# A change to a kernel

A Trainium2 kernel in Tile for eight cores. Each change is traced through the code before it is run; then its result is given, and at the end why.

## The inputs

From the reference program:

~~~python
D_MODEL = 1024
BATCH = 1
SEQ = 512
DEPTH = 1
GRID_W = 64
N_MEM = 256
D_HYENA = 512
HYENA_GROUPS = 8
HYENA_ORDER = 2
SHORT_CONV = 3
FILTER_BANDS = 16
FILTER_EMB = 1 + 2 * FILTER_BANDS
FILTER_FF = 64
DECAY_TARGET = 1e-2
FAST_DECAY_PCT = 0.3
SLOW_DECAY_PCT = 1.5
N_Q_HEADS = 8
N_KV_HEADS = 2
HEAD_DIM = 64
D_ATTN = N_Q_HEADS * HEAD_DIM
D_KV = N_KV_HEADS * HEAD_DIM
Q_BLOCK = 128
ROPE_THETA = 10000.0
D_MIX = D_HYENA + D_ATTN
D_IN = (HYENA_ORDER + 1) * D_HYENA + D_ATTN + 2 * D_KV
MEM_HEADS = 4
MEM_HEAD_DIM = 128
D_MEM_ATTN = MEM_HEADS * MEM_HEAD_DIM
N_GROUPS = 4
EXPERTS_PER_GROUP = 4
N_EXPERTS = N_GROUPS * EXPERTS_PER_GROUP
TOP_K = 2
D_EXPERT = 512
EPS = 1e-6
kernel_name = 'hybrid_hyena_gqa_hmoe_encoder'
~~~

The reference program's inputs, by name, type and shape, before any split over the cores:

~~~text
x: bfloat16 [1, 512, 1024]
mem: bfloat16 [1, 256, 1024]
norm_mix: bfloat16 [1, 1024]
w_in: bfloat16 [1, 1024, 2304]
hyena_short_w: bfloat16 [1, 3, 1536]
hyena_short_b: bfloat16 [1, 1536]
filt_w1: bfloat16 [1, 33, 64]
filt_b1: bfloat16 [1, 64]
filt_w2: bfloat16 [1, 64, 64]
filt_b2: bfloat16 [1, 64]
filt_w3: bfloat16 [1, 64, 2048]
filt_sin_freq: bfloat16 [1, 2, 64]
hyena_skip: bfloat16 [1, 2, 512]
attn_q_norm: bfloat16 [1, 64]
attn_k_norm: bfloat16 [1, 64]
out_norm_hyena: bfloat16 [1, 512]
out_norm_attn: bfloat16 [1, 512]
w_out: bfloat16 [1, 1024, 1024]
norm_xattn: bfloat16 [1, 1024]
norm_mem: bfloat16 [1, 1024]
w_q_mem: bfloat16 [1, 1024, 512]
w_k_mem: bfloat16 [1, 1024, 512]
w_v_mem: bfloat16 [1, 1024, 512]
mem_q_norm: bfloat16 [1, 128]
mem_k_norm: bfloat16 [1, 128]
w_o_mem: bfloat16 [1, 512, 1024]
norm_moe: bfloat16 [1, 1024]
w_router_grp: bfloat16 [1, 1024, 4]
b_router_grp: bfloat16 [1, 4]
w_router_exp: bfloat16 [1, 1024, 16]
b_router_exp: bfloat16 [1, 16]
w_gate: bfloat16 [1, 16, 1024, 512]
w_up: bfloat16 [1, 16, 1024, 512]
w_down: bfloat16 [1, 16, 512, 1024]
~~~

## The kernel

This version passes the check below. Parts that the changes do not touch are left out, as marked.

~~~python
import math
import ml_dtypes
import numpy as np
import concourse.bass as bass
from concourse import mybir
ALU = mybir.AluOpType
AF = mybir.ActivationFunctionType
AX = mybir.AxisListType
F32 = mybir.dt.float32
BF = mybir.dt.bfloat16
F16 = mybir.dt.float16
GROUPS = [list(range(8))]
EPS = 1e-6
L = 512
# ... lines 15 to 24 left out
        "w_gate": (None, c8, None, None),
        "w_up": (None, c8, None, None),
        "w_down": (None, c8, None, None),
    }
def _tables():
    t = np.arange(L, dtype=np.float64)
    th = np.pi * (2 * t + 1) / 1024.0
# ... lines 32 to 48 stand in the diff
    inv = 10000.0 ** (-np.arange(16) / 16.0)
    cs, sn = [], []
    for pos in (row, col):
        a = pos[:, None] * inv[None]
# ... lines 53 to 59 stand in the diff
    p = np.arange(128) % 16
    sel = (np.arange(4)[None, :, None] * 16 + p[:, None, None] == np.arange(64)[None, None, :]).reshape(128, 256)
    misc = np.concatenate([rope, upper], 1).astype(np.float32)
    miscb = np.concatenate([iota, sel], 1).astype(ml_dtypes.bfloat16)
    return tabf.reshape(128, -1), tabi.reshape(128, -1), zf, dec, misc, miscb, np.eye(128, dtype=np.float32)
def kernel(tc, ins, outs):
    nc = tc.nc
    V, A, P, PE, SY = nc.vector, nc.scalar, nc.gpsimd, nc.tensor, nc.sync
    tabf_np, tabi_np, zf_np, dec_np, misc_np, miscb_np, eye_np = _tables()
    tabf_d = nc.inline_tensor(tabf_np, name="tabf")
    tabi_d = nc.inline_tensor(tabi_np, name="tabi")
# ... lines 71 to 75 left out
    I = {k: v[0] for k, v in ins.items()}
    pid = SY.partition_id()
    with (
        tc.tile_pool(name="sb", bufs=1) as sb,
        tc.tile_pool(name="psum", bufs=8, space=bass.MemoryType.PSUM) as pp,
    ):
# ... lines 82 to 85 left out
        def bank(shape, dt=F32):
            return pp.tile(shape, dt, tag="b", name=nm("pb"))
        def mm(out, lhsT, rhs, start=True, stop=True):
            PE.matmul(out, lhsT, rhs, start=start, stop=stop)
        def tt(out, a, b, op=ALU.mult, eng=None):
            (eng or V).tensor_tensor(out=out, in0=a, in1=b, op=op)
        def stt(out, a, s, b, op0, op1):
            V.scalar_tensor_tensor(out=out, in0=a, scalar=s, in1=b, op0=op0, op1=op1)
        def split(hi, lo, src):
            A.activation(hi, src, AF.Copy)
            tt(lo, src, hi, ALU.subtract)
        def rsq(pool, ss, scale, n, p=128, bias=None):
            ln = pool.tile([p, n], F32, name=nm("ln"))
            r = pool.tile([p, n], F32, name=nm("rs"))
            A.activation(ln[:], ss, AF.Ln, scale=scale, bias=(bias if bias is not None else eps[0:p, :]))
            A.activation(r[:], ln[:], AF.Exp, scale=-0.5)
            return r
        junk = sb.tile([128, 512], BF, name="junk")
        P.memset(junk[:], 0.0)
# ... lines 105 to 115 stand in the diff
        wo = sb.tile([128, 8, 1024], BF, name="wo")
        wq = sb.tile([128, 8, 512], BF, name="wq")
        wom = sb.tile([128, 4, 1024], BF, name="wom")
        wgs = [sb.tile([128, 8, 512], BF, name="wg0")]
        wus = [sb.tile([128, 8, 512], BF, name="wu0")]
        misc = sb.tile([128, 640], F32, name="misc")
        miscb = sb.tile([128, 384], BF, name="miscb")
# ... lines 123 to 125 left out
        identf = sb.tile([128, 128], F32, name="identf")
        identb = sb.tile([128, 128], BF, name="identb")
        onesf = sb.tile([128, 128], F32, name="onesf")
        cra = sb.tile([32, 128], BF, name="cra")
        crb = sb.tile([32, 128], BF, name="crb")
        cols = sb.tile([128, 64], F32, name="cols")
# ... lines 132 to 134 left out
        xoT = sb.tile([128, 8, 64], BF, name="xoT")
        kva = sb.tile([128, 8, 4, 128], F16, name="kva")
        V.memset(cra[:], 0.0)
        V.memset(onesf[:], 1.0)
        V.memset(crb[:], 0.0)
        V.memset(eps[:], EPS)
        V.memset(zero1[:], 0.0)
# ... lines 142 to 153 stand in the diff
            SY.dma_start(cra[11:12, :].rearrange("t (j c) -> t j c", j=2), sbv[:, 0:2, bass.ds(pid * 64, 64)])
            SY.dma_start(cra[12:15, 0:64], swv[:, 2, bass.ds(pid * 64, 64)])
            SY.dma_start(cra[15:16, 0:64], sbv[:, 2, bass.ds(pid * 64, 64)])
            zf = fa((33, 512))
            A.dma_start(zf[:], zf_d[:])
            w1b = pa.tile([33, 64], BF, name="w1b")
            A.dma_start(w1b[:], I["filt_w1"])
            w2b = pa.tile([64, 64], BF, name="w2b")
            A.dma_start(cra[16:18, 0:64], I["filt_sin_freq"])
            tc.keep_in_program_order(P.dma_start(cra[0:8, :], I["norm_mix"].rearrange("(k p) -> k p", p=128)))
            tc.keep_in_program_order(P.dma_start(cra[18:19, 0:64], I["filt_b1"].unsqueeze(0)))
            tc.keep_in_program_order(P.dma_start(cra[19:20, 0:64], I["filt_b2"].unsqueeze(0)))
            tc.keep_in_program_order(P.dma_start(w2b[:], I["filt_w2"]))
            win = pa.tile([128, 8, 384], BF, tag="t8b", bufs=1, name="win")
            wv = I["w_in"].rearrange("(k p) n -> p k n", p=128)
            for j in range(4):
                SY.dma_start(win[:, :, j * 64:(j + 1) * 64], wv[:, :, bass.ds(pid * 64 + 512 * j, 64)])
            for j in range(2):
                SY.dma_start(win[:, :, 256 + j * 64:320 + j * 64], wv[:, :, bass.ds((pid // 4) * 64 + 2048 + 128 * j, 64)])
            for j, n in enumerate(("norm_xattn", "norm_mem", "norm_moe")):
                P.dma_start(crb[j * 8:8 + j * 8, :], I[n].rearrange("(k p) -> k p", p=128))
# ... lines 175 to 183 stand in the diff
            SY.dma_start(xo[:], I["x"][bass.ds(pid * 64, 64), :])
            gqk = pa.tile([128, 128], BF, name="gqk")
            P.dma_start(gqk[:, 0:64], I["attn_q_norm"].partition_broadcast(128))
            P.dma_start(gqk[:, 64:128], I["attn_k_norm"].partition_broadcast(128))
            skb = pa.tile([128, 2, 64], BF, name="skb")
            P.dma_start(skb[:], I["hyena_skip"].partition_broadcast(128))
            gmk = pa.tile([128, 128], BF, name="gmk")
            P.dma_start(gmk[:], I["mem_k_norm"].partition_broadcast(128))
            P.dma_start(rb[:, 0:4], I["b_router_grp"].partition_broadcast(64))
# ... lines 193 to 202 stand in the diff
            SY.dma_start(miscb[:], miscb_d[:])
            for j in range(2):
                SY.dma_start(tabi[:, j], tiv[:, j])
            mt = pa.tile([128, 1024], BF, name="mt")
            SY.dma_start(mt[:], I["mem"])
            wkv = pa.tile([128, 8, 256], BF, name="wkv")
            SY.dma_start(wkv[:, :, 0:128], I["w_k_mem"].rearrange("(k p) n -> p k n", p=128))
            SY.dma_start(wkv[:, :, 128:256], I["w_v_mem"].rearrange("(k p) n -> p k n", p=128))
            wov = I["w_out"].rearrange("(h r p) n -> h p r n", h=2, p=64)
            for h in range(2):
                SY.dma_start(wo[h * 64:(h + 1) * 64], wov[h])
            SY.dma_start(wq[:], I["w_q_mem"].rearrange("(k p) n -> p k n", p=128))
            SY.dma_start(wom[:], I["w_o_mem"].rearrange("(k p) n -> p k n", p=128))
            SY.dma_start(wgs[0][:], I["w_gate"][0].rearrange("(k p) n -> p k n", p=128))
            SY.dma_start(wus[0][:], I["w_up"][0].rearrange("(k p) n -> p k n", p=128))
            ET = mybir.EngineType
            order = tc.manual_schedule(engines={ET.PE, ET.Activation, ET.DVE})
            order.__enter__()
# ... lines 221 to 227 stand in the diff
                mm(fp[:], wmat[:], prev[:])
                return fp
            def sin_arg(j, fp):
                arg = fa((64, 512))
                A.activation(arg[:], fp[:], AF.Identity, scale=cols[0:64, 16 + j:17 + j], bias=fb[:, j:j + 1])
                return arg
            def sin_range(arg):
                n = fa((64, 512))
                V.tensor_scalar(out=n[:], in0=arg[:], scalar1=1.0 / (2 * math.pi), scalar2=MAGIC, op0=ALU.mult, op1=ALU.add)
                V.tensor_scalar(out=n[:], in0=n[:], scalar1=-MAGIC, scalar2=None, op0=ALU.add)
                stt(arg[:], n[:], -2 * math.pi, arg[:], ALU.mult, ALU.add)
                V.tensor_scalar(out=arg[:], in0=arg[:], scalar1=3.1415925, scalar2=-3.1415925, op0=ALU.min, op1=ALU.max)
            def sin_act(arg):
                act = fa((64, 512))
# ... lines 242 to 244 left out
            V.tensor_copy(identb[:], identf[:])
            fp1 = bank([64, 512])
            warm(fp1[:], 8)
            mm(fp1[:], w1f[:], zf[:])
            V.tensor_copy(w2f[:], w2b[:])
            ss = pa.tile([128, 4], F32, name="ss")
            scr = pa.tile([128, 1024], F32, tag="t4", bufs=2, name="scr")
            xT = pa.tile([128, 8, 512], BF, tag="xT", bufs=1, name="xT")
            def x_square(a):
                A.activation(scr[:], xt[:, a], AF.Square, accum_out=ss[:, a:a + 1])
            def x_transpose(kk):
                tp = bank([128, 2, 512], BF)
                for a in range(4):
                    for k2 in range(2):
                        k = 2 * kk + k2
                        PE.transpose(tp[:, k2, a * 128:(a + 1) * 128], xt[:, a, k * 128:(k + 1) * 128], identb[:])
                return tp
            def x_square_v(a):
                V.scalar_tensor_tensor(out=scr_v[:], in0=xt[:, a], scalar=1.0, in1=xt[:, a], op0=ALU.mult, op1=ALU.mult, accum_out=ss[:, a:a + 1])
            scr_v = pa.tile([128, 1024], F32, tag="t4", bufs=2, name="scr_v")
# ... lines 265 to 269 left out
            PE.transpose(cps[:], cra[:], identb[0:32, 0:32])
            V.tensor_copy(cols[:, 0:32], cps[:])
            tt(fb[:], cols[0:64, 16:18], cols[0:64, 18:20])
# ... lines 273 to 276 left out
            A.activation(xT[:, 0:2, :], xts[0][:], AF.Copy)
            A.activation(xT[:, 2:4, :], xts[1][:], AF.Copy)
# ... lines 279 to 282 left out
            wh = pa.tile([128, 8, 384], BF, tag="twh", bufs=1, name="wh")
            wl = pa.tile([128, 8, 384], BF, tag="twl", bufs=1, name="wl")
            def w_hi(k):
                A.activation(wh[:, k], win[:, k], AF.Copy, scale=cols[:, k:k + 1])
            def w_lo(k):
                stt(wl[:, k], win[:, k], cols[:, k:k + 1], wh[:, k], ALU.mult, ALU.subtract)
# ... lines 289 to 296 left out
                if k == 5:
                    sin_range(arg2)
                w_lo(k)
            def gated(ps, c0, c1, k):
                mm(ps[:], wh[:, k, c0:c1], xT[:, k, :], start=(k == 0), stop=False)
                mm(ps[:], wl[:, k, c0:c1], xT[:, k, :], start=False, stop=(k == 7))
            for k in range(5):
# ... lines 304 to 312 stand in the diff
            fd = pa.tile([128, 4, 2, 2, 64], F32, name="fd")
# ... lines 314 to 320 stand in the diff
            V.memset(fd[0:1, 0, :, 1, :], 0.0)
            for k in range(5, 8):
                gated(pvg, 0, 128, k)
            rbp = bank([128, 512])
            for a in range(4):
                mm(rbp[:, a * 128:(a + 1) * 128], onesf[:], diag[:, a])
            rstdB = pa.tile([128, 512], F32, name="rstdB")
            A.activation(rstdB[:], rbp[:], AF.Copy)
            for k in range(5, 8):
                gated(pg2, 128, 192, k)
            qkv = pa.tile([128, 4, 192], F32, name="qkv")
            def attn_project(a):
# ... lines 333 to 336 left out
                A.activation(qkv[:, a], qp[:], AF.Copy, scale=rstd[:, a:a + 1])
            attn_project(0)
            fs = pa.tile([128, 2, 4, 128], F32, tag="t4", bufs=2, name="fs")
            fshl = pa.tile([128, 2, 2, 4, 128], F16, tag="t8a", bufs=1, name="fshl")
            fsh, fsl = fshl[:, 0], fshl[:, 1]
            fab = pa.tile([128, 4, 256], F32, tag="t4", bufs=2, name="fab")
            for j, op in enumerate((ALU.add, ALU.subtract)):
                tt(fs[:, j].rearrange("p a (o c) -> p a o c", o=2), fd[:, :, :, 0], fd[:, :, :, 1], op, eng=(V if j == 0 else P))
            uvg = fa()
            tt(uvg[:], pvg[:], rstdB[:])
# ... lines 347 to 354 stand in the diff
            tt(fsl[:, 0], fs[:, 0], fsh[:, 0], ALU.subtract)
            short_taps(cvg, uvg, 128, 8)
            attn_project(1)
            A.activation(fsh[:, 1], fs[:, 1], AF.Copy)
            A.activation(fab[:].rearrange("p a b -> p (a b)"), fd[:].rearrange("p a o d c -> p (a o d c)"), AF.Abs)
            tt(fsl[:, 1], fs[:, 1], fsh[:, 1], ALU.subtract, eng=P)
            ug2 = fa((64, 512))
            tt(ug2[:], pg2[:], rstdB[0:64, :])
            attn_project(2)
            attn_project(3)
            fa2 = fa((128, 2, 256))
# ... lines 366 to 378 stand in the diff
            rSg = pa.tile([128, 4, 2, 2, 2, 16], F32, name="rSg")
            qr = pa.tile([128, 4, 128], F32, name="qr")
            vh = pa.tile([128, 4, 64], BF, name="vh")
            vl = pa.tile([128, 4, 64], F16, name="vl")
            def attn_rope_tables():
                for j in range(2):
                    tt(rCg[:, :, j], rC, gqk[:, j * 64:(j + 1) * 64].unsqueeze(1).to_broadcast([128, 4, 64]), eng=P)
                    rS5 = rS.rearrange("p a (s h m) -> p a s h m", s=2, h=2)
                    g4 = gqk[:, j * 64:(j + 1) * 64].rearrange("p (s h m) -> p s h m", s=2, h=2)
                    for h in range(2):
                        tt(rSg[:, :, j, :, h], rS5[:, :, :, h], g4[:, :, 1 - h].unsqueeze(1).to_broadcast([128, 4, 2, 16]), eng=P)
            def attn_rope_b(rqk):
                qn = fa((128, 4, 4, 2, 16))
                tt(qn[:].rearrange("p a (q s) h m -> p a q (s h m)", q=2), qkv[:, :, 0:128].rearrange("p a (q c) -> p a q c", q=2),
                   rqk[:].rearrange("p (a q) -> p a q", q=2).unsqueeze(3).to_broadcast([128, 4, 2, 64]))
                qs = fa((128, 4, 4, 2, 16))
                rSv = rSg[:].rearrange("p a j s h m -> p a (j s) h m")
# ... lines 396 to 485 stand in the diff
                for a in range(4):
                    PE.transpose(tp[:, a], cg2[:, a * 128:(a + 1) * 128], identf[0:64, 0:64])
                A.activation(g2T[:], tp[:], AF.Copy)
            Qhl = pa.tile([128, 512], F16, name="Qhl")
            Khh = pa.tile([128, 512], F16, name="Khh")
            Kl = pa.tile([64, 512], F16, name="Kl")
            Pm = pa.tile([128, 4, 512], F32, tag="t8b", bufs=1, name="Pm")
# ... lines 493 to 495 left out
            def attn_qk():
                tp = bank([128, 512])
                for a in range(4):
                    PE.transpose(tp[:, a * 128:(a + 1) * 128], qr[:, a], identf[:])
                kf = fa((64, 512))
                A.activation(kf[:], tp[64:128, :], AF.Copy)
                A.activation(Qhl[0:64, :], tp[0:64, :], AF.Copy)
                A.activation(Khh[64:128, :], tp[64:128, :], AF.Copy)
                V.tensor_copy(Khh[0:64, :], kf[:])
                tt(Kl[:], kf[:], Khh[0:64, :], ALU.subtract, eng=P)
                ql = fa((64, 512))
                tt(ql[:], tp[0:64, :], Qhl[0:64, :], ALU.subtract)
                A.activation(Qhl[64:128, :], ql[:], AF.Copy)
# ... lines 509 to 513 left out
            def attn_softmax(a, sp):
                V.tensor_reduce(out=mx[:, a:a + 1], in_=sp[:], axis=AX.X, op=ALU.max)
                V.tensor_scalar(out=nmx[:, a:a + 1], in0=mx[:, a:a + 1], scalar1=-0.125, scalar2=None, op0=ALU.mult)
                A.activation(Pm[:, a], sp[:], AF.Exp, scale=0.125, bias=nmx[:, a:a + 1], accum_out=sm[:, a:a + 1])
            PThl = pa.tile([128, 2, 4, 512], F16, tag="t8a", bufs=1, name="PThl")
            PTh, PTl = PThl[:, 0], PThl[:, 1]
            def attn_pt(kt):
                tp = bank([128, 512])
                for a in range(4):
                    PE.transpose(tp[:, a * 128:(a + 1) * 128], Pm[:, a, kt * 128:(kt + 1) * 128], identf[:])
                split(PTh[:, kt], PTl[:, kt], tp[:])
            Yt = pa.tile([128, 4, 128], F32, name="Yt")
            def attn_pv():
                op_ = bank([128, 4, 64])
                n_ = 0
                for kt in range(4):
                    for a in range(4):
                        for pp_, vv in ((PTh, vh), (PTh, vl), (PTl, vh)):
                            mm(op_[:, a], pp_[:, kt, a * 128:(a + 1) * 128], vv[:, kt], start=(n_ == 0), stop=(n_ == 47))
                            n_ += 1
                e4 = pa.tile([128, 4], F32, name="e4")
                stt(e4[:], sm[:], EPS * 64, sm[:], ALU.mult, ALU.mult)
                group_norm(Yt[:, :, 64:128], op_[:], e4)
            def group_norm(dst, src, extra):
                s2 = fa((128, 4, 64))
                A.activation(s2[:], src, AF.Square)
                s1 = pa.tile([128, 4], F32, name=nm("gs"))
                V.tensor_reduce(out=s1[:], in_=s2[:], axis=AX.X, op=ALU.add)
                if extra is not None:
                    tt(s1[:], s1[:], extra[:], ALU.add)
# ... lines 544 to 546 left out
                tt(dst, src, r[:].unsqueeze(2).to_broadcast([128, 4, 64]))
            kvo = sb.tile([128, 4, 128], F16, name="kvo")
            mss = pa.tile([128, 1], F32, name="mss")
            mTh = pa.tile([128, 8, 128], BF, tag="twh", bufs=1, name="mTh")
            mTl = pa.tile([128, 8, 128], F16, tag="twl", bufs=1, name="mTl")
            def mem_transpose():
                tp = bank([128, 8, 128], BF)
                for k in range(8):
                    PE.transpose(tp[:, k], mt[:, k * 128:(k + 1) * 128], identb[:])
                mT = pa.tile([128, 8, 128], BF, tag="xT", bufs=1, name="mT")
                A.activation(mT[:], tp[:], AF.Copy)
                scr2 = pa.tile([128, 1024], F32, tag="t4", bufs=2, name="scr2")
                A.activation(scr2[:], mt[:], AF.Square, accum_out=mss[:])
                mg = pa.tile([128, 8, 128], F32, tag="t4", bufs=2, name="mg")
                tt(mg[:], mT[:], cols[:, 40:48].unsqueeze(2).to_broadcast([128, 8, 128]), eng=P)
                P.tensor_copy(mTh[:], mg[:])
                tt(mTl[:], mg[:], mTh[:], ALU.subtract, eng=P)
# ... lines 564 to 571 left out
            def mem_project_b(kvp):
                kvs = pa.tile([128, 256], F32, name="kvs")
                A.activation(kvs[:], kvp[:], AF.Copy, scale=rm[:])
                kss = pa.tile([128, 1], F32, name="kss")
                ksq = fa((128, 128))
                A.activation(ksq[:], kvs[:, 0:128], AF.Square, accum_out=kss[:])
                rk = rsq(pa, kss[:], 1.0 / 128, 1)
                kn = sb.tile([128, 128], F32, name="kn")
                stt(kn[:], kvs[:, 0:128], rk[:], gmk[:], ALU.mult, ALU.mult)
# ... lines 581 to 589 stand in the diff
            PE.transpose(cps[:], crb[:], identb[0:32, 0:32])
            A.activation(cols[:, 32:64], cps[:], AF.Copy)
            rm = mem_transpose()
            z1 = fa((128, 4, 64))
            yp_ = inverse_mm(Yh, Yl, 0, None)
            yp_ = inverse_mm(Yh, Yl, 1, yp_)
            attn_softmax(0, sps[0])
            inverse_out(yp_, g1T[:], z1)
            zh = pa.tile([128, 4, 64], BF, tag="zh", bufs=2, name="zh1")
            zl = pa.tile([128, 4, 64], F16, tag="zl", bufs=2, name="zl1")
            split(zh[:], zl[:], z1[:])
            g2_transpose(cg2)
            attn_softmax(1, sps[1])
# ... lines 603 to 609 stand in the diff
            yp_ = inverse_mm(Yh, Yl, 1, yp_)
# ... lines 611 to 632 stand in the diff
            cc = block.__enter__()
            inc = cc.remote_dma_broadcast_einops(yr[:], yhl[:].rearrange("p s a t -> p s (a t)"), remote_sem=cc.sems[0],
                                                 rearrange="R p S f -> S p R f")
            cc.wait_inc(cc.sems[0], inc, acquire=[yr[:]])
            V.tensor_copy(xoT[:], xop[:])
            order.__exit__(None, None, None)
        with tc.tile_pool(name="pb", bufs=1, reuse_waits="tile") as pb:
            wds = [pb.tile([128, 4, 1024], BF, name=f"wd{e}") for e in range(2)]
            wgs.append(pb.tile([128, 8, 512], BF, name="wg1"))
            wus.append(pb.tile([128, 8, 512], BF, name="wu1"))
# ... lines 643 to 648 left out
            P.memset(ldi[:], 0.0)
            order = tc.manual_schedule(engines={ET.PE})
            order.__enter__()
            x1h = pb.tile([128, 8, 64], BF, name="x1h")
            x1l = pb.tile([128, 8, 64], F16, name="x1l")
            xgT = pb.tile([128, 8, 64], F32, name="xgT")
            xh = pb.tile([128, 8, 64], BF, name="xh")
            xl = pb.tile([128, 8, 64], F16, name="xl")
            sq1 = pb.tile([128, 8, 64], F32, name="sq1")
            for hf in range(2):
# ... lines 659 to 668 left out
                if hf == 0:
                    ktp = bank([128, 128])
                    PE.transpose(ktp[:], kn[:], identf[:])
                sl = slice(4 * hf, 4 * hf + 4)
                tt(xgT[:, sl], q, cols[:, 32 + 4 * hf:36 + 4 * hf].unsqueeze(2).to_broadcast([128, 4, 64]))
                split(xh[:, sl], xl[:, sl], xgT[:, sl])
                A.activation(sq1[:, sl], q, AF.Square)
                A.activation(x1h[:, sl], q, AF.Copy)
                tt(x1l[:, sl], q, x1h[:, sl], ALU.subtract)
                if hf == 0:
                    A.activation(kvo[:, 0], ktp[:], AF.Copy, scale=cols[:, 57:58])
                    stt(kvo[:, 1], ktp[:], cols[:, 57:58], kvo[:, 0], ALU.mult, ALU.subtract)
                    inc = cc.remote_dma_broadcast_einops(kva[:].rearrange("p r a b -> p r (a b)"), kvo[:].rearrange("p a b -> p (a b)"),
                                                         remote_sem=cc.sems[1], repeat="R p f -> S p R f")
                    cc.wait_inc(cc.sems[1], inc, acquire=[kva[:]])
                    block.__exit__(None, None, None)
                    for w in (wds[0], wgs[1], wus[1], wds[1]):
                        P.tensor_copy(w[:, 0, 0:1], kva[:, 0, 0, 0:1])
                    SY.dma_start(wds[0][:], I["w_down"][0].rearrange("(k p) n -> p k n", p=128))
                    SY.dma_start(wgs[1][:], I["w_gate"][1].rearrange("(k p) n -> p k n", p=128))
                    SY.dma_start(wus[1][:], I["w_up"][1].rearrange("(k p) n -> p k n", p=128))
                    SY.dma_start(wds[1][:], I["w_down"][1].rearrange("(k p) n -> p k n", p=128))
# ... lines 691 to 693 left out
            n_ = 0
            for k in range(8):
                for h in range(4):
                    for xx in (xh, xl):
                        mm(qp[:, h], wq[:, k, h * 128:(h + 1) * 128], xx[:, k], start=(n_ == 0), stop=(n_ == 63))
                        n_ += 1
            qh = pb.tile([128, 4, 64], BF, name="qh")
            ql = pb.tile([128, 4, 64], F16, name="ql")
            split(qh[:], ql[:], qp[:])
# ... lines 703 to 707 left out
            for k in range(8):
                for j in range(2):
                    mm(stat[64 * j:64 * j + 64, 2:3], sq1[:, k], onesf[:, 0:1], start=(k == 0), stop=(k == 7))
            warm(sp[:], 2)
            sp = sp[:].rearrange("p (a b) -> p a b", a=2)
            for hh in range(2):
                for h2 in range(2):
                    h = 2 * hh + h2
                    for n_, (qq, kk) in enumerate(((qh, 0), (ql, 0), (qh, 1))):
                        mm(sp[64 * h2:64 * h2 + 64, hh], qq[:, h], kva[:, 2 * h:2 * h + 2, kk], start=(n_ == 0), stop=(n_ == 2))
                if hh == 0:
                    for h in range(4):
                        mm(stat[64 * (h % 2):64 * (h % 2) + 64, h // 2:h // 2 + 1], sqq[:, h], onesf[:, 0:1])
            epq = pb.tile([128, 1], F32, name="epq")
            V.tensor_scalar(out=epq[:], in0=stat[:, 2:3], scalar1=EPS / 1024, scalar2=EPS * EPS, op0=ALU.mult, op1=ALU.add)
# ... lines 723 to 725 left out
            V.tensor_scalar(out=rqs[:], in0=rq[:], scalar1=isc, scalar2=None, op0=ALU.mult)
# ... lines 727 to 735 left out
            stt(nq[:], mq[:], -1.0, rqs[:], ALU.mult, ALU.mult)
            for hh in range(2):
                A.activation(Pq[:, hh], sp[:, hh], AF.Exp, scale=rqs[:, hh:hh + 1], bias=nq[:, hh:hh + 1], accum_out=sq4[:, hh:hh + 1])
                for m in range(2):
                    PE.transpose(tp[:, hh, m], Pq[:, hh, m * 128:(m + 1) * 128], identf[:])
            V.reciprocal(rs4[:], sq4[:])
            for hh in range(2):
                V.tensor_scalar(out=dg[:, hh], in0=identf[:], scalar1=rs4[:, hh:hh + 1], scalar2=None, op0=ALU.mult)
            rbq = bank([128, 2, 128])
            for hh in range(2):
                mm(rbq[:, hh], onesf[:], dg[:, hh])
            rB = pb.tile([128, 4, 64], F32, name="rB")
            pqh = pb.tile([128, 2, 2, 2, 64], F16, name="pqh")
            pql = pb.tile([128, 2, 2, 2, 64], F16, name="pql")
            for hh in range(2):
                split(pqh[:, hh].rearrange("p m h t -> p m (h t)"), pql[:, hh].rearrange("p m h t -> p m (h t)"), tp[:, hh])
            A.activation(rB[:].rearrange("p h t -> p (h t)"), rbq[:].rearrange("p a b -> p (a b)"), AF.Copy)
# ... lines 753 to 755 left out
            for h in range(4):
                n_ = 0
                for m in range(2):
                    for vv, pq_ in ((2, pqh), (3, pqh), (2, pql)):
                        mm(ot[:, h], kva[:, 2 * h + m, vv], pq_[:, h // 2, m, h % 2], start=(n_ == 0), stop=(n_ == 5))
                        n_ += 1
# ... lines 762 to 764 left out
            ol_ = pb.tile([128, 4, 64], F16, name="olo")
            split(oh_[:], ol_[:], on[:])
            x2T = pb.tile([128, 8, 64], F32, name="x2T")
            qs2 = [bank([128, 4, 64]) for _ in range(2)]
            for hf in range(2):
                for n_, xx in enumerate((x1h, x1l)):
                    mm(qs2[hf][:], identb[:], xx[:, 4 * hf:4 * hf + 4], start=(n_ == 0), stop=False)
# ... lines 772 to 820 left out
            def send_h3(hf):
                inch.append(cc.remote_dma_broadcast_einops(h3a[hf][:], h3[:, hf * 512:(hf + 1) * 512], remote_sem=cc.sems[6 * hf],
# ... lines 823 to 835 left out
            inc = cc.remote_dma_broadcast_einops(gr[:], gt[:], remote_sem=cc.sems[1], rearrange="R (q r) S e -> S (R r) q e", sizes={"r": 16})
# ... lines 837 to 869 left out
            for k2 in range(4):
# ... lines 871 to 877 left out
                dst = Xe[:, 2 * k2:2 * k2 + 2].rearrange("p k e s -> p k (e s)")
# ... lines 879 to 885 left out
            sg = bank([128, 2, 2])
# ... lines 887 to 927 left out
            def more():
# ... lines 929 to 940 left out
                sg = bank([128, 2, 2])
# ... lines 942 to 949 left out
                for e in range(2):
# ... lines 951 to 963 left out
                    for h in range(2):
                        yp = bank([128, 512])
# ... lines 966 to 968 left out
                for h in range(2):
                    for qd in range(4):
                        yp = bank([128, 512])
# ... lines 972 to 981 left out
            def down(e, h):
                yp = bank([128, 512])
# ... lines 984 to 989 left out
            def scatter(c):
                for q2 in range(2):
                    yp = bank([128, 2, 256])
# ... lines 993 to 1000 left out
            def lead():
                return cc.remote_dma_broadcast_einops(ld[:], ldi[:], remote_sem=cc.sems[2], repeat="R p f -> S p R f")
# ... lines 1003 to 1005 left out
            def reduce(c, inc):
                cc.wait_inc(cc.sems[2 + c], inc, acquire=[yis[c][:]] + ([ld[:]] if c == 0 else []))
                yp = bank([64, 256])
# ... lines 1009 to 1011 left out
                return cc.remote_dma_broadcast_einops(oas[c][:], obs[c][:], remote_sem=cc.sems[7 + c], repeat="R p f -> S p R f")
# ... lines 1013 to 1052 left out
~~~

## The check

Each version is built for the chip and then run in the instruction-level simulator with its race detector on. The run must end, and the outputs must be finite and agree with the reference within bounds. A version can fail by a data race, a semaphore race, a deadlock, NaN or inf, wrong values, a read of memory that it has not written, or a refusal by the build. The simulator fills memory that was never written with NaN and refuses most reads of bytes that still belong to an earlier tile. Tile gives a tile its slot at its first write; tiles of one tag take their slots in the order in which the code first writes them, while other ready work may be reordered; a deadlock over slots is found when the kernel is built.

## Change 1, to the kernel above

~~~diff
--- before.py
+++ after.py
@@ -32,17 +32,19 @@
     ang = t[:, None] * th[None, :]
     C, S = np.cos(ang), np.sin(ang)
     def hilo(a):
-        a = a.reshape(4, 128, L).transpose(1, 0, 2)
+        a = a.reshape(-1, 128, a.shape[1]).transpose(1, 0, 2)
         h = a.astype(np.float16)
         return np.stack([h, (a - h.astype(np.float64)).astype(np.float16)], 1)
+    perm = np.arange(L).reshape(2, 128, 2).transpose(2, 0, 1).reshape(-1)
+    C, S = C[perm, :256], S[perm, :256]
     tabf = np.stack([hilo(C), hilo(S)], 1)
     tabi = np.stack([hilo(C.T), hilo(S.T)], 1)
     tt = np.linspace(0.0, 1.0, L, dtype=np.float32).astype(np.float64)[:, None]
     bands = np.linspace(1e-4, 15, 16, dtype=np.float32).astype(np.float64)[None]
     w = ((2.0 * math.pi / L) * np.arange(L))[:, None]
-    zf = np.concatenate([tt, np.cos(bands * w), np.sin(bands * w)], -1).T.astype(np.float32)
+    zf = np.concatenate([tt, np.cos(bands * w), np.sin(bands * w)], -1)[perm].T.astype(np.float32)
     d = np.abs(np.linspace(math.log(1e-2) / 1.5, math.log(1e-2) / 0.3, 512))
-    dec = np.exp(-tt * d[None, :])
+    dec = np.exp(-tt * d[None, :])[perm]
     dec = dec.reshape(4, 128, 8, 64).transpose(2, 1, 0, 3).reshape(8, 128, 256).astype(np.float32)
     row = np.repeat(np.arange(8), 64).astype(np.float64)
     col = np.tile(np.arange(64), 8).astype(np.float64)
@@ -53,7 +55,7 @@
         cs += [np.cos(a), np.cos(a)]
         sn += [-np.sin(a), np.sin(a)]
     cs, sn = np.concatenate(cs, -1), np.concatenate(sn, -1)
-    rope = np.stack([cs, sn], 0)
+    rope = np.stack([cs[perm], sn[perm]], 0)
     rope = rope.reshape(2, 4, 128, 64).transpose(2, 0, 1, 3).reshape(128, 512)
     iota = np.broadcast_to(np.arange(128, dtype=np.float64)[None], (128, 128))
     upper = np.triu(np.ones((128, 128)), 1)
@@ -105,11 +107,6 @@
         def warm(ap, n):
             for _ in range(n):
                 mm(ap, junk[:, 0:ap.shape[0]], junk[:])
-        dbg_t = globals().get("DBG")
-        def dbg(name, ap, dt=F32):
-            if dbg_t:
-                d = nc.dram_tensor("dbg_" + name, list(ap.shape), dt)
-                nc.sync.dma_start(d[:], ap)
         A.preload_act_table_set("trig_and_small")
         eps = sb.tile([128, 1], F32, name="eps")
         zero1 = sb.tile([128, 1], F32, name="zero1")
@@ -142,12 +139,12 @@
         with tc.tile_pool(name="pa", bufs=1) as pa:
             def fa(shape=(128, 512), dt=F32):
                 n_ = nm("ta")
-                return pa.tile(list(shape), dt, tag="tA", bufs=7, name=n_)
+                return pa.tile(list(shape), dt, tag="tA", bufs=12, name=n_)
             xt = pa.tile([128, 4, 1024], BF, tag="t8a", bufs=1, name="xt")
-            xv = I["x"].rearrange("(a p) d -> p a d", p=128)
+            xv = I["x"].rearrange("(h p r) d -> r p h d", r=2, h=2)
             SY.dma_start(identf[:], eye_d[:])
-            SY.dma_start(xt[:, 0:2], xv[:, 0:2])
-            SY.dma_start(xt[:, 2:4], xv[:, 2:4])
+            SY.dma_start(xt[:, 0:2], xv[0])
+            SY.dma_start(xt[:, 2:4], xv[1])
             swv = I["hyena_short_w"].rearrange("t (j c) -> t j c", j=3)
             sbv = I["hyena_short_b"].unsqueeze(0).rearrange("o (j c) -> o j c", j=3)
             SY.dma_start(cra[8:11, :].rearrange("t (j c) -> t j c", j=2), swv[:, 0:2, bass.ds(pid * 64, 64)])
@@ -175,9 +172,10 @@
             P.dma_start(crb[25:26, 0:128], I["mem_q_norm"].unsqueeze(0))
             P.dma_start(crb[24:25, 0:64], I["out_norm_hyena"].unsqueeze(0))
             P.dma_start(crb[24:25, 64:128], I["out_norm_attn"].unsqueeze(0))
-            w3b = pa.tile([64, 4, 64], BF, name="w3b")
+            w3b = pa.tile([128, 4, 64], BF, name="w3b")
             w3v = I["filt_w3"].rearrange("k (q c) -> k q c", q=4)
-            SY.dma_start(w3b[:], w3v[:, :, bass.ds(pid * 64, 64)])
+            for h in range(2):
+                SY.dma_start(w3b[64 * h:64 * h + 64], w3v[:, :, bass.ds(pid * 64, 64)])
             dec = pa.tile([128, 4, 64], F32, name="dec")
             SY.dma_start(dec[:], dec_d.rearrange("c p f -> c p f")[bass.ds(pid, 1)].rearrange("c p (a f) -> p (c a) f", a=4))
             xo = pa.tile([64, 1024], BF, name="xo")
@@ -193,10 +191,10 @@
             P.dma_start(rb[:, 4:20], I["b_router_exp"].partition_broadcast(64))
             P.dma_start(wrb[:, :, 0:4], I["w_router_grp"].rearrange("(k p) n -> p k n", p=128))
             P.dma_start(wrb[:, :, 4:20], I["w_router_exp"].rearrange("(k p) n -> p k n", p=128))
-            tabf = pa.tile([128, 2, 2, 4, 512], F16, name="tabft")
-            tabi = pa.tile([128, 2, 2, 4, 512], F16, name="tabit")
+            tabf = pa.tile([128, 2, 2, 4, 256], F16, name="tabft")
+            tabi = pa.tile([128, 2, 2, 2, 512], F16, name="tabit")
             tfv = tabf_d.rearrange("p (c a b n) -> p c a b n", c=2, a=2, b=4)
-            tiv = tabi_d.rearrange("p (c a b n) -> p c a b n", c=2, a=2, b=4)
+            tiv = tabi_d.rearrange("p (c a b n) -> p c a b n", c=2, a=2, b=2)
             for j in range(2):
                 SY.dma_start(tabf[:, j], tfv[:, j])
             SY.dma_start(misc[:], misc_d[:])
@@ -221,7 +219,6 @@
             MAGIC = 12582912.0
             w1f = pa.tile([33, 64], F32, name="w1f")
             w2f = pa.tile([64, 64], F32, name="w2f")
-            w3f = pa.tile([64, 256], F32, name="w3f")
             fb = pa.tile([64, 2], F32, name="fb")
             def sin_mm(prev, wmat):
                 fp = bank([64, 512])
@@ -304,9 +301,11 @@
                 gated(pvg, 0, 128, k)
                 gated(pg2, 128, 192, k)
             act2 = sin_act(arg2)
+            acthl = pa.tile([128, 512], F16, name="acthl")
+            A.activation(acthl[0:64, :], act2[:], AF.Copy)
+            tt(acthl[64:128, :], act2[:], acthl[0:64, :], ALU.subtract)
             A.preload_act_table_set("natural_log_exp_and_others")
             rstd = rsq(pa, ss[:], 1.0 / 1024, 4)
-            V.tensor_copy(w3f[:], w3b[:].rearrange("p a b -> p (a b)"))
             diag = fa((128, 4, 128))
             for a in range(4):
                 V.tensor_scalar(out=diag[:, a], in0=identf[:], scalar1=rstd[:, a:a + 1], scalar2=None, op0=ALU.mult)
@@ -314,7 +313,7 @@
             for h in range(2):
                 fp = bank([128, 2, 256])
                 for a in range(2):
-                    mm(fp[:, a], act2[:, (2 * h + a) * 128:(2 * h + a + 1) * 128], w3f[:])
+                    mm(fp[:, a], acthl[:, (2 * h + a) * 128:(2 * h + a + 1) * 128], w3b[:].rearrange("p a b -> p (a b)"))
                 for a in range(2):
                     tt(fd[:, 2 * h + a].rearrange("p o d c -> p (o d) c"), fp[:, a].rearrange("p (q c) -> p q c", q=4),
                        dec[:, 2 * h + a].unsqueeze(1).to_broadcast([128, 4, 64]))
@@ -347,8 +346,11 @@
             def short_base(dst, u, p, c0):
                 A.activation(dst[:], u[:], AF.Identity, scale=cols[0:p, c0 + 1:c0 + 2], bias=cols[0:p, c0 + 3:c0 + 4])
             def short_taps(dst, u, p, c0):
-                stt(dst[:, 1:512], u[:, 0:511], cols[0:p, c0:c0 + 1], dst[:, 1:512], ALU.mult, ALU.add)
-                stt(dst[:, 0:511], u[:, 1:512], cols[0:p, c0 + 2:c0 + 3], dst[:, 0:511], ALU.mult, ALU.add)
+                before, after = cols[0:p, c0:c0 + 1], cols[0:p, c0 + 2:c0 + 3]
+                stt(dst[:, 1:256], u[:, 256:511], before, dst[:, 1:256], ALU.mult, ALU.add)
+                stt(dst[:, 256:512], u[:, 0:256], before, dst[:, 256:512], ALU.mult, ALU.add)
+                stt(dst[:, 0:256], u[:, 256:512], after, dst[:, 0:256], ALU.mult, ALU.add)
+                stt(dst[:, 256:511], u[:, 1:256], after, dst[:, 256:511], ALU.mult, ALU.add)
             A.activation(fsh[:, 0], fs[:, 0], AF.Copy)
             cvg = fa()
             short_base(cvg, uvg, 128, 8)
@@ -366,13 +368,22 @@
             tt(fa2[:], fab[:, 0:2], fab[:, 2:4], ALU.add, eng=P)
             fa1 = fa((128, 256))
             tt(fa1[:], fa2[:, 0], fa2[:, 1], ALU.add, eng=P)
+            vgp = bank([128, 4, 128])
+            for a in range(4):
+                PE.transpose(vgp[:, a], cvg[:, a * 128:(a + 1) * 128], identf[:])
+            zh = pa.tile([128, 4, 64], BF, tag="zh", bufs=2, name="zh0")
+            zl = pa.tile([128, 4, 64], F16, tag="zl", bufs=2, name="zl0")
+            g1T = pa.tile([128, 4, 64], F32, name="g1T")
             def attn_rope_a():
                 sq = fa((128, 4, 128))
                 A.activation(sq[:], qkv[:, :, 0:128], AF.Square)
                 ssq = pa.tile([128, 8], F32, name="ssq")
+                A.activation(zh[:], vgp[:, :, 0:64], AF.Copy)
                 V.tensor_reduce(out=ssq[:], in_=sq[:].rearrange("p a (q c) -> p (a q) c", q=2), axis=AX.X, op=ALU.add)
+                tt(zl[:], vgp[:, :, 0:64], zh[:], ALU.subtract)
                 return rsq(pa, ssq[:], 1.0 / 64, 8)
             rqk = attn_rope_a()
+            A.activation(g1T[:], vgp[:, :, 64:128], AF.Copy)
             rC = misc[:, 0:256].rearrange("p (a c) -> p a c", a=4)
             rS = misc[:, 256:512].rearrange("p (a c) -> p a c", a=4)
             rCg = pa.tile([128, 4, 2, 64], F32, name="rCg")
@@ -396,90 +407,105 @@
                 for h in range(2):
                     tt(qs[:, :, :, h], qn[:, :, :, 1 - h], rSv[:, :, :, h], eng=P)
                 tt(qr[:], qn[:].rearrange("p a s h m -> p a (s h m)"), rCg[:].rearrange("p a j c -> p a (j c)"))
-                A.activation(vh[:], qkv[:, :, 128:192], AF.Copy)
-                tt(vl[:], qkv[:, :, 128:192], vh[:], ALU.subtract, eng=P)
                 return qs
             def attn_rope_c(qs):
                 tt(qr[:], qr[:], qs[:].rearrange("p a s h m -> p a (s h m)"), ALU.add)
             attn_rope_tables()
             qs = attn_rope_b(rqk)
-            attn_rope_c(qs)
-            cg2 = fa((64, 512))
-            short_base(cg2, ug2, 64, 12)
             def spectrum(j):
-                kp = bank([128, 4, 128])
-                for ft in range(4):
-                    n_ = 0
-                    for a in range(4):
-                        for th_, ff in ((0, fsh), (0, fsl), (1, fsh)):
-                            mm(kp[:, ft], tabf[:, j, th_, a, ft * 128:(ft + 1) * 128], ff[:, j, a], start=(n_ == 0), stop=(n_ == 11))
-                            n_ += 1
+                kp = bank([128, 2, 2, 128])
+                for ft in range(2):
+                    for par in range(2):
+                        n_ = 0
+                        for a in (2 * par, 2 * par + 1):
+                            for th_, ff in ((0, fsh), (0, fsl), (1, fsh)):
+                                mm(kp[:, par, ft], tabf[:, j, th_, a, ft * 128:(ft + 1) * 128], ff[:, j, a], start=(n_ == 0), stop=(n_ == 5))
+                                n_ += 1
                 return kp
-            vgp = bank([128, 4, 128])
-            for a in range(4):
-                PE.transpose(vgp[:, a], cvg[:, a * 128:(a + 1) * 128], identf[:])
-            kps = [spectrum(0)]
-            zh = pa.tile([128, 4, 64], BF, tag="zh", bufs=2, name="zh0")
-            zl = pa.tile([128, 4, 64], F16, tag="zl", bufs=2, name="zl0")
-            split(zh[:], zl[:], vgp[:, :, 0:64])
-            g1T = pa.tile([128, 4, 64], F32, name="g1T")
-            A.activation(g1T[:], vgp[:, :, 64:128], AF.Copy)
-            np_ = bank([128, 256])
-            mm(np_[:], onesf[:], fa1[:])
-            kps.append(spectrum(1))
             rn = pa.tile([128, 2, 64], F32, name="rnrm")
             nrm = pa.tile([128, 2, 2, 64], F32, name="nrm")
-            KK = [pa.tile([128, 4, 2, 64], F32, name=f"KK{j}") for j in range(2)]
-            def spectra_scale():
+            KK = [pa.tile([128, 2, 2, 2, 64], F32, name=f"KK{j}") for j in range(2)]
+            rnb = rn[:].rearrange("p o c -> p (o c)").unsqueeze(1).to_broadcast([128, 4, 128])
+            skbb = skb[:].rearrange("p o c -> p (o c)").unsqueeze(1).to_broadcast([128, 2, 128])
+            def spectra_norm(np_):
                 A.activation(nrm[:].rearrange("p o d c -> p (o d c)"), np_[:], AF.Copy)
                 stt(rn[:], nrm[:, :, 0], EPS, nrm[:, :, 1], ALU.add, ALU.add)
                 V.reciprocal(rn[:], rn[:])
-                rnb = rn[:].rearrange("p o c -> p (o c)").unsqueeze(1).to_broadcast([128, 4, 128])
-                skbb = skb[:].rearrange("p o c -> p (o c)").unsqueeze(1).to_broadcast([128, 4, 128])
-                for j in range(2):
-                    kv = KK[j][:].rearrange("p f o c -> p f (o c)")
-                    tt(kv, kps[j][:], rnb)
-                    if j == 0:
-                        tt(kv, kv, skbb, ALU.add, eng=P)
-            def forward(o, zh, zl):
+            def spectra_scale(j, kp):
+                eo = fa((128, 2, 2, 128))
+                tt(eo[:].rearrange("p r f c -> p (r f) c"), kp[:].rearrange("p r f c -> p (r f) c"), rnb)
+                if j == 0:
+                    tt(eo[:, 0], eo[:, 0], skbb, ALU.add, eng=P)
+                return eo
+            def spectra_fold(j, eo):
+                for sg, op in enumerate((ALU.add, ALU.subtract)):
+                    tt(KK[j][:, sg].rearrange("p f o c -> p f (o c)"), eo[:, 0], eo[:, 1], op)
+            kps = [spectrum(0)]
+            np_ = bank([128, 256])
+            mm(np_[:], onesf[:], fa1[:])
+            spectra_norm(np_)
+            eo0 = spectra_scale(0, kps[0])
+            A.activation(vh[:], qkv[:, :, 128:192], AF.Copy)
+            cg2 = fa((64, 512))
+            short_base(cg2, ug2, 64, 12)
+            attn_rope_c(qs)
+            kps.append(spectrum(1))
+            eo1 = spectra_scale(1, kps[1])
+            spectra_fold(0, eo0)
+            spectra_fold(1, eo1)
+            tt(vl[:], qkv[:, :, 128:192], vh[:], ALU.subtract, eng=P)
+            def forward_mm(zh, zl):
+                Zs = []
+                for ft in range(2):
+                    Z = bank([128, 2, 2, 64])
+                    for par in range(2):
+                        for cs in range(2):
+                            n_ = 0
+                            for a in (2 * par, 2 * par + 1):
+                                for th_, zz in ((0, zh), (0, zl), (1, zh)):
+                                    mm(Z[:, par, cs], tabf[:, cs, th_, a, ft * 128:(ft + 1) * 128], zz[:, a], start=(n_ == 0), stop=(n_ == 5))
+                                    n_ += 1
+                    Zs.append(Z)
+                return Zs
+            def forward_times(o, Zs):
+                Ts = []
+                for ft in range(2):
+                    Zf = fa((128, 2, 2, 64))
+                    odd = fa((128, 2, 64))
+                    A.activation(odd[:], Zs[ft][:, 1], AF.Copy)
+                    for sg, op in enumerate((ALU.add, ALU.subtract)):
+                        tt(Zf[:, sg], Zs[ft][:, 0], odd[:], op)
+                    T1 = fa((128, 2, 2, 64))
+                    T2 = fa((128, 2, 2, 64))
+                    for T, kk_, e in ((T2, KK[1], P if ft == 0 else V), (T1, KK[0], V)):
+                        tt(T[:], Zf[:], kk_[:, :, ft, o].unsqueeze(2).to_broadcast([128, 2, 2, 64]), eng=e)
+                    Ts.append((T1, T2))
+                return Ts
+            def forward_fold(Ts):
                 Yh = pa.tile([128, 2, 2, 2, 64], BF, tag="Yh", bufs=1, name=nm("Yh"))
                 Yl = pa.tile([128, 2, 2, 2, 64], F16, tag="Yl", bufs=1, name=nm("Yl"))
-                for h in range(2):
-                    Z = bank([128, 2, 2, 64])
-                    for f2 in range(2):
-                        ft = 2 * h + f2
-                        for cs in range(2):
-                            n_ = 0
-                            for a in range(4):
-                                for th_, zz in ((0, zh), (0, zl), (1, zh)):
-                                    mm(Z[:, cs, f2], tabf[:, cs, th_, a, ft * 128:(ft + 1) * 128], zz[:, a], start=(n_ == 0), stop=(n_ == 11))
-                                    n_ += 1
-                    T1 = fa((128, 2, 2, 64))
-                    T2 = fa((128, 2, 2, 64))
+                for ft in range(2):
+                    T1, T2 = Ts[ft]
                     Y = fa((128, 2, 2, 64))
-                    for T, kk_ in ((T1, KK[0]), (T2, KK[1])):
-                        tt(T[:], Z[:], kk_[:, 2 * h:2 * h + 2, o].unsqueeze(1).to_broadcast([128, 2, 2, 64]))
-                    tt(Y[:, 0], T1[:, 0], T2[:, 1], ALU.subtract)
-                    tt(Y[:, 1], T1[:, 1], T2[:, 0], ALU.add)
-                    split(Yh[:, h], Yl[:, h], Y[:])
+                    W = fa((128, 2, 2, 64))
+                    tt(Y[:, :, 0], T1[:, :, 0], T2[:, :, 1], ALU.subtract)
+                    tt(Y[:, :, 1], T1[:, :, 1], T2[:, :, 0], ALU.add)
+                    for par, op in enumerate((ALU.add, ALU.subtract)):
+                        tt(W[:, par], Y[:, 0], Y[:, 1], op)
+                    split(Yh[:, ft], Yl[:, ft], W[:])
                 return Yh, Yl
-            def inverse_mm(Yh, Yl, h, yp):
+            def inverse_mm(Yh, Yl, ft, yp):
                 if yp is None:
                     yp = bank([128, 4, 64])
-                n_ = 48 * h
+                n_ = 24 * ft
                 for a in range(4):
-                    for f2 in range(2):
-                        ft = 2 * h + f2
-                        for cs in range(2):
-                            for th_, yy in ((0, Yh), (0, Yl), (1, Yh)):
-                                mm(yp[:, a], tabi[:, cs, th_, ft, a * 128:(a + 1) * 128], yy[:, h, cs, f2], start=(n_ == 0), stop=(n_ == 95))
-                                n_ += 1
+                    for cs in range(2):
+                        for th_, yy in ((0, Yh), (0, Yl), (1, Yh)):
+                            mm(yp[:, a], tabi[:, cs, th_, ft, a * 128:(a + 1) * 128], yy[:, ft, a // 2, cs], start=(n_ == 0), stop=(n_ == 47))
+                            n_ += 1
                 return yp
             def inverse_out(yp, gate, out):
                 stt(out[:], yp[:], 1.0 / 512, gate, ALU.mult, ALU.mult)
-            def inverse(Yh, Yl, gate, out):
-                yp = inverse_mm(Yh, Yl, 1, inverse_mm(Yh, Yl, 0, None))
-                inverse_out(yp, gate, out)
             g2T = pa.tile([128, 4, 64], F32, name="g2T")
             def g2_transpose(cg2):
                 tp = bank([128, 4, 64])
@@ -581,9 +607,10 @@
                 A.activation(kvo[:, 2], kvs[:, 128:256], AF.Copy)
                 tt(kvo[:, 3], kvs[:, 128:256], kvo[:, 2], ALU.subtract, eng=P)
                 return kn
-            spectra_scale()
+            Zs = forward_mm(zh, zl)
+            Ts = forward_times(0, Zs)
             attn_qk()
-            Yh, Yl = forward(0, zh, zl)
+            Yh, Yl = forward_fold(Ts)
             short_taps(cg2, ug2, 64, 12)
             sps = [attn_score_mm(a) for a in range(2)]
             cps = bank([128, 32], BF)
@@ -603,7 +630,7 @@
             sps += [attn_score_mm(a) for a in range(2, 4)]
             for a in range(2, 4):
                 attn_softmax(a, sps[a])
-            Yh, Yl = forward(1, zh, zl)
+            Yh, Yl = forward_fold(forward_times(1, forward_mm(zh, zl)))
             for kt in range(4):
                 attn_pt(kt)
             yp_ = inverse_mm(Yh, Yl, 0, None)
@@ -611,22 +638,21 @@
             z2 = fa((128, 4, 64))
             inverse_out(yp_, g2T[:], z2)
             group_norm(Yt[:, :, 0:64], z2[:], None)
-            dbg("z2", z2[:])
             attn_pv()
             V.tensor_copy(wr[:], wrb[:])
             kvp = mem_project_a()
             xop = bank([128, 8, 64], BF)
             for k in range(8):
                 PE.transpose(xop[:, k], xo[:, k * 128:(k + 1) * 128], identb[0:64, 0:64])
-            dbg("Yt", Yt[:])
             yhl = sb.tile([128, 8, 2, 64], F16, name="yhl")
             tp = bank([128, 512])
             warm(tp[:], 2)
             for a in range(4):
                 PE.transpose(tp[:, a * 128:(a + 1) * 128], Yt[:, a], identf[:])
-            tpv = tp[:].rearrange("p (s t) -> p s t", s=8)
-            A.activation(yhl[:, :, 0], tpv, AF.Copy, scale=cols[:, 56:57])
-            stt(yhl[:, :, 1], tpv, cols[:, 56:57], yhl[:, :, 0], ALU.mult, ALU.subtract)
+            tpv = tp[:].rearrange("p (r s m) -> p r s m", r=2, s=8)
+            yh_, yl_ = (yhl[:, :, j].rearrange("p s (m r) -> p r s m", r=2) for j in range(2))
+            A.activation(yh_, tpv, AF.Copy, scale=cols[:, 56:57])
+            stt(yl_, tpv, cols[:, 56:57], yh_, ALU.mult, ALU.subtract)
             kn = mem_project_b(kvp)
             yr = sb.tile([128, 8, 128], F16, name="yr")
             block = tc.collective(replica_groups=GROUPS, shared_outs=[yr[:], kva[:]], sems=2)
~~~

### Trace

1. Hunks in order.
 - `_tables`: `perm`, half-width `C`/`S`, permuted `zf`, `dec`, `rope`.
 - `dbg` goes, calls included.
 - Tag `tA` goes from 7 to 12 slots.
 - `xt` loads through a new view.
 - `w3b` becomes [128,4,64], loaded twice.
 - `tabf`/`tabi` halve.
 - `w3f` goes; `acthl` (F16) arrives.
 - `short_taps` becomes four `stt`.
 - `vgp`, `zh`, `zl`, `g1T` move earlier.
 - Spectrum, forward and inverse become even/odd.
 - `yhl` is written through a permuted view.

2. Token order. `np.arange(L).reshape(2,128,2).transpose(2,0,1)` gives [r,h,p] = 256h+2p+r, so positions 0–255 are even tokens and 256–511 odd. The view `"(h p r) d -> r p h d"` gives the same, with `xv[0]` filling a=0,1 as [128,2,1024]. First: a=0,p=0 is token 0; middle: a=1,p=0 is 256; last: a=3,p=127 is 511. `rope`, `dec` and `zf` use the same `perm`. The line `fd[0:1, 0, :, 1, :]` still means t=0, since perm[0]=0. Consistent.

3. Table shapes. `C` is [512,256]; `hilo` gives (128,2,4,256), `tabf` (128,2,2,4,256). `C.T` is [256,512], giving `tabi` (128,2,2,2,512). The `tfv` (b=4, n=256) and `tiv` (b=2, n=512) views and the tiles agree.

4. Space. `tabf` and `tabi` drop from 16 KiB to 8 KiB each, and `w3f` frees 1 KiB. `tA` gains 5 × 2 KiB and `acthl` 1 KiB. `KK` stays at 2 KiB each. Net about 6 KiB less.

5. Filter product. `acthl[0:64]` is the F16 part of `act2`; `tt(acthl[64:128, :], act2[:], acthl[0:64, :], subtract)` writes the residue. Both inputs start in partition 0, so the two-input quadrant hang in the Trainium skill's VectorE page does not arise; only the output starts at 64, a quadrant boundary. `w3b` rows 0–63 and 64–127 are loaded by the h loop from the same weights, so K=128 yields (hi+lo)·w3. All of `acthl` and `w3b` is written before the matmul, and Tile orders those writers. An F16 operand against a BF one also occurs in `tabf` against `zh`. Closed.

6. Taps. Even column m is token 2m, odd column 256+m is 2m+1. Before, even: m=1 needs token 1, column 256; `dst[:,1:256]` from `u[:,256:511]` gives that, and m=255 takes column 510, token 509. Before, odd: column 256 takes column 0. After, even: column 255 (token 510) takes column 511. After, odd: column 256 (token 1) takes column 1 (token 2), and column 510 (token 509) takes 255. Token 0 has no predecessor and 511 no successor. Correct.

7. Half spectrum. With angle π(2f+1)/1024, frequency 511−f has angle π minus it: the cosine gains (−1)^t, the sine −(−1)^t. So cosine is E±O, and sine at the mirror is −(E−O). `spectra_fold` and `Zf` store E+O and E−O, leaving mirror sines negated in both. `Y[:,:,0]` has a product of two sines, where the signs cancel; `Y[:,:,1]` is stored negated. The inverse needs (−1)^t(Yc cos + stored Ys sin), exactly `W[:,0]` = sum for even tokens and `W[:,1]` = difference for odd. `inverse_mm` takes `yy[:, ft, a // 2, cs]`, and a//2 is the parity. The skip, a unit impulse at t=0, belongs to the even part alone: `eo[:, 0]` plus `skbb`. Scale 1/512 still holds.

8. Matmul flags. `spectrum`: per (ft,par), 2×3 = 6 matmuls, stop at 5; four groups run in sequence in one bank. Does a start destroy a neighbour? The Trainium skill's PSUM page says it clears bits, not data, and each group is complete before the next. `Z` likewise. `inverse_mm`: n_ runs 0–23 for ft=0 and 24–47 for ft=1, one start, stop at 47; regions first touched later find clear bits and overwrite, and ft=1 accumulates. Correct.

9. Operand shapes. `kk_[:, :, ft, o].unsqueeze(2)` is [128,2,1,64], broadcast over cs against Zf [sg,cs,c]. `tt(Zf[:, sg], Zs[ft][:, 0], odd[:])` has one PSUM input because `odd` was copied to SBUF. The GpSimd operands `Zf`, `KK[1]`, T2 and `eo` are in SBUF. No PSUM reaches GpSimd.

10. Slots of `tA`. At `forward_times(0, …)` `ug2` and `cg2` are live; `eo0`, `eo1`, `qn`, `qs`, `fa1` have had their last readers. Two trips add Zf, odd, T2, T1 each: 10. Then four T tiles plus two, plus `kf` and `ql`: 8. `forward_fold` adds Y and W twice: 10 with kf/ql released. The limit is 12. T2 on GpSimd is first written before T1 and waits only on Zf and KK[1]. No cycle.

11. Banks and in-order engines. `vgp`, `kps[0]`, `np_`, `kps[1]` and two `Z` make at most six, with `vgp` free after `g1T`. `Zs` are freed by `forward_times` before `attn_qk`. Could ACT stall on `zh` inside `attn_rope_a`? It needs the `vgp` transposes, which need the `cvg` taps, earlier in VectorE order. `np_` needs `fa1` from GpSimd, which waits on nothing later. `Yh`/`Yl` (one slot) are rewritten after both inverse matmuls, earlier on TensorE. Closed.

12. Moved reads. `vl` reads `vh`, written on ACT before it; `attn_pv` reads both far later. `attn_rope_c` still precedes `attn_qk`, which reads `qr`. `spectra_fold(0, eo0)` follows the GpSimd add, a tracked dependency.

13. Output view. tp column = 256r+32s+m is token 2(32s+m)+r = 64s+2m+r; `"p s (m r) -> p r s m"` puts it at t=2m+r. First: column 0 → s0,t0; middle: 256 → s0,t1; last: 511 → s7,t63. The pattern has three free dims (steps 1, 128, 2) for the `stt`; the rope `tt` lines also use three. The broadcast still reads contiguous `yhl`, fully written.

14. Left-out lines could still call a removed name such as `dbg` or `inverse`; nothing printed does. Attention treats all 512 keys alike in the printed softmax and PV, so a permuted order is harmless there.

15. Weighing: no fault was found. The riskiest new access is the strided `yl_` write, closed by the index map in step 13; next is the mirror sign, closed by `W[:, par]`. The forecast is a pass.

Verdict before the run: it passes the check (chance of passing: 83 in 100).

### Result

The version was refused by the build.

~~~text
AssertionError: scalar_tensor_tensor: in1 lowers to [[1024, 128], [1, 2], [128, 8], [2, 32]], which has 3 free dimensions of more than one element; the compiler back end takes at most two besides the partition dimension (contiguous dimensions merge: slice or rearrange the operand so that they do, or issue one scalar_tensor_tensor per outer index) (the compiler back end: "ScalarTensorTensor instruction requires 2D or 3D inputs")
~~~

## Trying a fix

The message refuses a scalar_tensor_tensor whose in1 keeps three free dimensions, where two is the limit. Its pattern is that of `yh_` in `stt(yl_, tpv, cols[:, 56:57], yh_, ALU.mult, ALU.subtract)`. A row of `yhl` has 8·2·64 = 1024 elements. The view `"p s (m r) -> p r s m"` gives r step 1 count 2, s step 128 count 8 and m step 2 count 32, and none of these merge. The change brought this view in; before it, the operand was [128, 8, 64]. Step 13 counted the three dimensions but supported them with `tt` lines, which are a different instruction. A repair must keep the token permutation with at most two free dimensions per `stt`. One `stt` per r leaves s and m for `yl_` and `yh_`, and a contiguous 256-element run of `tpv`. The other printed `stt` calls have at most two.

~~~diff
--- before.py
+++ after.py
@@ -653,5 +653,6 @@
             yh_, yl_ = (yhl[:, :, j].rearrange("p s (m r) -> p r s m", r=2) for j in range(2))
             A.activation(yh_, tpv, AF.Copy, scale=cols[:, 56:57])
-            stt(yl_, tpv, cols[:, 56:57], yh_, ALU.mult, ALU.subtract)
+            for r in range(2):
+                stt(yl_[:, r], tpv[:, r], cols[:, 56:57], yh_[:, r], ALU.mult, ALU.subtract)
             kn = mem_project_b(kvp)
             yr = sb.tile([128, 8, 128], F16, name="yr")
~~~

Each `stt` now has free counts 8 and 32 on `yl_` and `yh_`, and the two together write the same 512 elements with the same values. No tile, bank or slot is added. The activation into `yh_` keeps three free dimensions, but it was built before the refused line. The remaining risk is a fault that shows only at scheduling or in simulation, such as the 12 slots of `tA` or a wrong value in the parity arithmetic, and the trace closes both. Chance of passing: 85 in 100.

The patched version passed the check.

The run confirms that the builder takes the split form and that the outputs agree with the reference; it was not run on a chip. The patch cures the fault. It keeps the permuted token order and gives up only the single call, since two `stt` calls now write what one wrote. `A.activation(yh_, tpv, ...)` keeps its three-dimensional output view and passed unpatched, so no second place needs mending.

## Why change 1 failed

The deciding rule is the builder's: an operand of `scalar_tensor_tensor` may keep at most two free dimensions once contiguous ones have merged. It comes from the message. Before the change the token axis of `yhl[:, :, 1]` stayed whole, so the operands of this `stt` were within the limit. The repaired calls use an operand form that the instruction accepts and write the same values.

On a chip. The build refuses this version, so no program exists and nothing reaches a chip.

The trace in hindsight. Step 13 went wrong. It counted correctly, "three free dimensions (steps 1, 128, 2) for the `stt`", then closed on "the rope `tt` lines also use three". One instruction's operand limit was assumed to hold for another.

The printed code gave cause for doubt: every other printed `stt` needs at most two free dimensions once merged. `stt(rn[:], nrm[:, :, 0], ...)` has steps 128 and 1 on that input, and each operand of `short_taps` has one. Among the printed lines, the change introduced the first `stt` with three. That was reason to doubt the precedent.

Step 9 examined broadcast operands of `tt` and none of `stt`. Step 15 named the `yl_` write as the riskiest but let an index map close it, which proves values, not legality. The patched version bears the map out: the same positions, written by two calls, passed.

To carry over. When a change hands a rearranged view to `scalar_tensor_tensor`, merge the contiguous dimensions of each operand and count the free dimensions of more than one element that remain: the builder takes at most two, and a `tensor_tensor` with three is no precedent.
